# A change to a kernel

A Trainium2 kernel in raw Bass. Each change is traced through the code before it is run; then its result is given, and at the end why.

## The inputs

From the reference program:

~~~python
D_MODEL = 1024
BATCH = 1
SEQ = 512
DEPTH = 1
DEC_BATCH = 1
DEC_SEQ = 64
PAST_LEN = 128
CHUNK = 64
Q_BLOCK = 128
ROPE_THETA = 500000.0
EPS = 1e-6
H_A = 8
Q_LORA = 384
KV_LORA = 256
QK_NOPE = 64
QK_ROPE = 32
V_A = 128
MLA_SCALE = 1.0 / math.sqrt(QK_NOPE + QK_ROPE)
H_B = 8
D_B = 64
V_B = 2 * D_B
ROT_B = D_B // 4
DIFF_SCALE = 1.0 / math.sqrt(D_B)
N_GROUPS = 4
EXP_PER_GROUP = 8
N_EXPERTS = N_GROUPS * EXP_PER_GROUP
TOP_K_IN_GROUP = 2
D_EXPERT = 256
D_PLE = 256
IN_SIZES = (Q_LORA, KV_LORA, QK_ROPE, H_B * 2 * D_B, H_B * 2 * D_B, H_B * V_B, D_MODEL, D_MODEL)
IN_COLS = sum(IN_SIZES)
IN_OFFSETS = tuple(sum(IN_SIZES[:i + 1]) for i in range(len(IN_SIZES) - 1))
kernel_name = 'hybrid_mla_diffattn_hmoe_stream_step'
~~~

The reference program's inputs, by name, type and shape:

~~~text
x_prompt: float32 [1, 512, 1024]
x_sample: float32 [1, 64, 1024]
p_prompt: float32 [1, 1, 512, 256]
p_sample: float32 [1, 1, 64, 256]
cache_mla_ckv: float32 [1, 1, 128, 256]
cache_mla_krope: float32 [1, 1, 128, 32]
cache_diff_k: float32 [1, 1, 128, 8, 2, 64]
cache_diff_v: float32 [1, 1, 128, 8, 128]
g_mix: float32 [1, 1024]
w_in: float32 [1, 1024, 5792]
g_q_lat: float32 [1, 384]
w_uq: float32 [1, 384, 768]
g_kv_lat: float32 [1, 256]
w_uk: float32 [1, 256, 512]
w_uv: float32 [1, 256, 1024]
g_mla_qn: float32 [1, 64]
g_mla_qr: float32 [1, 32]
g_mla_kn: float32 [1, 64]
g_mla_kr: float32 [1, 32]
g_diff_q: float32 [1, 64]
g_diff_k: float32 [1, 64]
lambda_q1: float32 [1, 64]
lambda_k1: float32 [1, 64]
lambda_q2: float32 [1, 64]
lambda_k2: float32 [1, 64]
g_diff_sub: float32 [1, 128]
w_out: float32 [1, 1024, 1024]
g_ffn: float32 [1, 1024]
w_router_grp: float32 [1, 1024, 4]
b_router_grp: float32 [1, 4]
w_router_exp: float32 [1, 1024, 32]
b_router_exp: float32 [1, 32]
w_exp_in: float32 [1, 32, 1024, 512]
w_exp_out: float32 [1, 32, 256, 1024]
g_ple: float32 [1, 1024]
w_ple_gate: float32 [1, 1024, 1024]
w_ple_proj: float32 [1, 256, 1024]
~~~

## The kernel

This version passes the check below. Parts that the changes do not touch are left out, as marked.

~~~python
import math
from contextlib import ExitStack
import numpy as np
import concourse.bass as bass
from concourse import mybir
F32 = mybir.dt.float32
F32R = mybir.dt.float32r
I32 = mybir.dt.int32
U32 = mybir.dt.uint32
ACT = mybir.ActivationFunctionType
ALU = mybir.AluOpType
AX = mybir.AxisListType
P = 128
D = 1024
SEQ, DEC, PAST = 512, 64, 128
CHUNK = 64
PT = SEQ // P
TILES = PT + 1
ROWS = [P] * PT + [DEC]
TOK = TILES * P
# ... lines 21 to 24 left out
H = 8
QL, KVL, NOPE, RD = 384, 256, 64, 32
HD = NOPE + RD
MLA_SCALE = 1.0 / math.sqrt(HD)
DB = 64
VB = 128
# ... lines 31 to 33 left out
NG, EPG = 4, 8
NE = NG * EPG
DE = 256
DP = 256
SLOTS = P // 2
NBLK = NE + (2 * (SEQ + DEC) - 2) // SLOTS
MORE = -(-(SEQ + DEC) // SLOTS) - 1
REAL = SEQ + DEC
NASSIGN = 2 * REAL
# ... lines 43 to 45 left out
    def __init__(self, name, kind, src, col, width, kt, tiles, lhs, split, half=0):
        self.name, self.kind, self.src, self.col, self.width = name, kind, src, col, width
        self.kt, self.tiles, self.lhs, self.split, self.half = kt, tiles, lhs, split, half
def plan():
    columns, at = {}, 0
# ... lines 51 to 70 left out
def trunk(nc, a, o):
# ... lines 72 to 74 left out
    start = {id(ph): sum(len(x) for x in phases[:i]) for i, ph in enumerate(phases)}
    units = number([(i, t) for i, c in enumerate(items) for t in range(c.tiles)])
    granules = number([(i, g) for i, c in enumerate(items) if c.split for g in range(c.kt // 2)])
    normed = number([(i, t) for i, c in enumerate(items) if c.kind == "norm" for t in range(c.tiles)])
    normitems = number([i for i, c in enumerate(items) if c.kind == "norm"])
    RAW, RING = 3, 2
# ... lines 81 to 93 stand in the diff
        return 2 if c.name == "uk" else 1 if c.kind == "norm" else 0
    tgroups = [("x", t, s) for t in range(TILES) for s in range(2)]
# ... lines 96 to 108 left out
    with ExitStack() as ctx:
        def sb(name, shape, dt=F32, c=ctx):
            return c.enter_context(nc.sbuf_tensor(name, shape, dt))
        def sem(name):
            return ctx.enter_context(nc.semaphore(name))
        def dram(name, shape, dt=F32):
            return nc.dram_tensor(name, shape, dt, kind="Internal").ap()
        acc = ctx.enter_context(nc.psum_tensor("acc", [P, 6, 512], F32))
        tp = ctx.enter_context(nc.psum_tensor("tp", [P, 2, 512], F32))
        va_rows = dram("va_rows", [TOK + P, D])
        hn_rows = dram("hn_rows", [REAL, D])
        y_rows = dram("y_rows", [NASSIGN, D])
        pj_rows = dram("pj_rows", [TOK, D])
        ident = sb("ident", [P, P])
# ... lines 123 to 130 left out
        zs = sb("zs", [P, 6, 512])
# ... lines 132 to 157 left out
        lhi2 = sb("lhi2", [P, 8, TOK], F32R, c=halves2)
        llo2 = sb("llo2", [P, 8, TOK], F32R, c=halves2)
        halves2.close()
        early.close()
        h = sb("h", [P, TILES, D])
        src_row = sb("src_row", [P, PAIRS + 2], I32)
        dst_row = sb("dst_row", [P, PAIRS], I32)
        gate_of = sb("gate_of", [P, PAIRS])
        expert_of = sb("expert_of", [1, 2 * PAIRS + 2], I32)
        n_blocks = sb("n_blocks", [1, 2], I32)
# ... lines 168 to 206 stand in the diff
        r_z = [part(96, 48), part(144, 48)]
        ss_x, r_x = part(192, 5), part(200, 5)
# ... lines 209 to 211 left out
        pair = part(312, 2)
        ld_start, ld_const = sem("ld_start"), sem("ld_const")
        ld_x = [sem(f"ld_x{t}") for t in range(TILES)]
        ld_raw = [sem(f"ld_raw{s}") for s in range(RAW)]
# ... lines 216 to 219 left out
        z_done, z_copied = sem("z_done"), sem("z_copied")
        sq_done, ss_done, rstd_done, y_done = sem("sq_done"), sem("ss_done"), sem("rstd_done"), sem("y_done")
        t_done, t_copied, hi_copied, pt_copied = sem("t_done"), sem("t_copied"), sem("hi_copied"), sem("pt_copied")
# ... lines 223 to 239 left out
        def wait_group_copied(eng, key):
            if key in copied:
                eng.wait_ge(t_copied, copied[key] + 1)
            elif key[0] == "hn":
                eng.wait_ge(hn_copied, 2 * key[1] + key[2] + 1)
            else:
                eng.wait_ge(pt_copied, pt[key] + 1)
        def wait_bank_for(eng, key):
            if tg[key] >= 2:
                wait_group_copied(eng, tgroups[tg[key] - 2])
# ... lines 250 to 252 left out
            return sum(dmas_of(n) for n in range(i + 1) if items[n].tiles > t)
        def uses_zs(i):
# ... lines 255 to 261 stand in the diff
        def uv_tile(t):
            return raw[:, t // 2, t % 2, :]
        def kas(t):
            flat = [pr, prT, qz][max(t - 3, 0)][:, :, :, :].rearrange("p a b c -> p (a b c)")
            at = t * H * HD if t < 4 else 0
            return flat[:, at:at + H * HD]
        def wait_slot_free(eng, i, t):
            before = [n for n in range(i) if uses_zs(n) and items[n].tiles > t]
# ... lines 270 to 273 left out
            if c.kind == "norm" and c.name != "uk":
                eng.wait_ge(t_done, tg[(n, t, subs(n) - 1)] + 1)
            if c.name == "uk":
                eng.wait_ge(y_done, y_index[(n, t)] + 1)
            if c.kind in ("residual", "ple"):
                eng.wait_ge(y_done, y_index[(n, t)] + 1)
            if c.name == "proj":
                eng.wait_ge(pj_sent[t], 16)
            if out_count(n, t):
                eng.wait_ge(outz[t], 16 * out_count(n, t))
# ... lines 284 to 315 left out
        def wait_ring_free(eng, n):
# ... lines 317 to 319 left out
            if (i, g) in inner_granules:
                eng.wait_ge(w_used, inner_granules[(i, g)] + 1)
            else:
                eng.wait_ge(z_done, units[(i, items[i].tiles - 1)] + 1)
        def phase_items(ph):
            return range(start[id(ph)], start[id(ph)] + len(ph))
        ds = bass.ds
        ss_h, sum_h, r_h = part(368, 10), part(320, 5), part(328, 5)
        ss_f, r_f = part(336, 6), part(344, 5)
        h_sq, h_rstd, hn_done, hn_sent = sem("h_sq"), sem("h_rstd"), sem("hn_done"), sem("hn_sent")
        hn_copied = sem("hn_copied")
        ld_g, ld_late = sem("ld_g"), sem("ld_late")
        ones_set = sem("ones_set")
        logits_done, grp_shift, grp_exp, exp2_in, exp2_out = (
# ... lines 334 to 346 stand in the diff
        moe_done = sem("moe_done")
        ld_y, y_added, f_sq, f_rstd, fn_done, ld_p = (
# ... lines 349 to 362 stand in the diff
            for dst, src in ((w_r[:, :, 0:NG], a["w_rg"].rearrange("(k p) n -> p k n", p=P)),
                             (w_r[:, :, NG:NG + NE], a["w_re"].rearrange("(k p) n -> p k n", p=P)),
# ... lines 365 to 368 left out
                             (before[:, :], a["c_before"])):
                sp.dma_start(dst, src).then_inc(ld_late, 16)
# ... lines 371 to 384 stand in the diff
            sp.dma_start(grow[:, :], a["g_ple"].partition_broadcast(P)).then_inc(ld_g, 16)
            for i in (residual_last + 1, residual_last + 2):
                for t in range(TILES):
# ... lines 388 to 414 stand in the diff
                    sp.wait_ge(y_added, t - 2)
# ... lines 416 to 424 stand in the diff
            for t in range(TILES + 1):
                if t < TILES:
                    pe.wait_ge(hn_done, t + 1)
                    for s in range(2):
                        turn(("hn", t, s), [xn[:, t, j * P:j * P + P] for j in range(4 * s, 4 * s + 4)])
                if t == 0:
                    pe.wait_ge(ld_late, 16 * 7)
                    pe.wait_ge(z_copied, units[(residual_last + 2, TILES - 1)] + 1)
# ... lines 433 to 435 left out
                for k in range(8):
                    mm = pe.matmul(acc[:, t, 0:NG + NE], xnT[:, t % 2, k, :], w_r[:, k, :], start=(k == 0),
                                   stop=(k == 7))
                mm.then_inc(logits_done, 1)
# ... lines 440 to 442 left out
            mm = pe.matmul(ranks, before[:, :], R["hot"][:, :, :], start=True, stop=False)
            for u in range(TILES):
                left = TILES - u
                mm = pe.matmul(ranks[:, u + 1:, :], ones[:, :],
                               R["hot"][:, u, :].unsqueeze(1).broadcast_to([P, left, NE]), start=False,
                               stop=(u == TILES - 1))
            mm.then_inc(rank_done, 1)
            pe.wait_ge(plan_in, 1)
            for n in range(2 * TILES):
                mm = pe.matmul(acc[:, 0, 0:3 * PAIRS], R["in_block"][:, n, :], R["what"][:, n, :], start=(n == 0),
# ... lines 453 to 532 stand in the diff
                    act.wait_ge(t_done, tg[("hn", t, s)] + 1)
                    if t >= 2:
                        act.wait_ge(logits_done, t - 1)
                    act.activation(xnT[:, t % 2, 4 * s:4 * s + 4, :],
                                   tp[:, tg[("hn", t, s)] % 2, :].rearrange("p (k r) -> p k r", r=P),
                                   ACT.Copy).then_inc(hn_copied, 1)
            act.wait_ge(grp_shift, 1)
            act.activation(R["e_grp"], R["shifted"], ACT.Exp).then_inc(grp_exp, 1)
# ... lines 541 to 591 stand in the diff
                    if t:
                        act.wait_ge(f_sq, t)
                    act.activation(zs[:, 4:6, :].rearrange("p a b -> p (a b)"), h[:, t, :], ACT.Square,
# ... lines 595 to 598 left out
            run(ple, EARLY)
        R, at = {}, 0
# ... lines 601 to 621 left out
        at = base + TILES * NE
# ... lines 623 to 629 left out
        def late_vector(dve, link, halve_lo, split_lo, run):
# ... lines 631 to 703 left out
                ins = dve.tensor_reduce(R["slot"][:, j * TILES:j * TILES + TILES], R["hot1"][:, j, :, :], AX.X,
                                        ALU.add)
            link(ins)
            for j in range(2):
                ins = dve.tensor_tensor(R["slot"][:, j * TILES:j * TILES + TILES],
                                        R["slot"][:, j * TILES:j * TILES + TILES], token[:, :, 2], ALU.add)
# ... lines 710 to 715 left out
            link(dve.scalar_tensor_tensor(R["slot"], R["nge"], -float(P), R["slot"], ALU.mult, ALU.add))
            link(dve.tensor_scalar(R["slot"], R["slot"], float(P), None, ALU.add))
# ... lines 718 to 739 left out
            pl3 = acc[:, 0, 0:3 * PAIRS].rearrange("p (a b) -> p a b", b=PAIRS)
            dve.tensor_scalar(R["pl"][:, 0, :], pl3[:, 0, :], -1.0, 0.0, ALU.add, ALU.max)
            link(dve.tensor_scalar(R["pl"][:, 1, :], pl3[:, 1, :], 0.0, 4.0 * NASSIGN, ALU.is_equal, ALU.mult))
            link(dve.tensor_tensor(R["pl"][:, 1, :], pl3[:, 1, :], R["pl"][:, 1, :], ALU.add))
            link(dve.tensor_scalar(R["pl"][:, 1, :], R["pl"][:, 1, :], -1.0, None, ALU.add))
            dve.tensor_copy(gate_of[:, 0:PAIRS], pl3[:, 2, :])
            dve.tensor_copy(src_row[:, 0:PAIRS], R["pl"][:, 0, :])
# ... lines 747 to 800 stand in the diff
                    rows = ROWS[t]
                    if t == 0:
                        dve.wait_ge(ld_y[0], 16)
                        link(dve.tensor_tensor(h[0:rows, t, :], h[0:rows, t, :], ysum[0:rows, t, 1, :], ALU.add))
                    else:
                        dve.wait_ge(y_summed, t)
                    dve.tensor_tensor(h[0:rows, t, :], h[0:rows, t, :], ysum[0:rows, t % 3, 0, :],
                                      ALU.add).then_inc(y_added, 1)
                if 1 <= t <= TILES:
# ... lines 810 to 813 left out
                    dve.scalar_tensor_tensor(hp[:, u % 2, :], h[:, u, :], r_f[:, u:u + 1], grow[:, :], ALU.mult,
                                             ALU.mult).then_inc(fn_done, 1)
# ... lines 816 to 818 left out
            dve.wait_ge(ld_pj, 16)
            run(ple, EARLY)
        def late_gpsimd(pool, link, inverse_rms):
            pool.memset(ones[:, :], 1.0).then_inc(ones_set, 1)
            for t in range(TILES):
                pool.wait_ge(h_sq, TILES + t + 1)
                link(pool.tensor_tensor(sum_h[:, t:t + 1], ss_h[:, 2 * t:2 * t + 1], ss_h[:, 2 * t + 1:2 * t + 2],
                                        ALU.add))
# ... lines 827 to 870 stand in the diff
                    rows = ROWS[t]
# ... lines 872 to 874 left out
                    pool.tensor_tensor(ysum[0:rows, t % 3, 0, :], ysum[0:rows, t % 3, 0, :],
                                       ysum[0:rows, t % 3, 1, :], ALU.add).then_inc(y_summed, 1)
# ... lines 877 to 881 left out
            for t in range(TILES):
                pool.wait_ge(y_done, y_index[(ple_first + 1, t)] + 1)
# ... lines 884 to 890 left out
        def load_granule(sp, i, g):
            c, n = items[i], granules[(i, g)]
            if n >= RAW:
                sp.wait_ge(lo_done, n - RAW + 1)
            src = a[c.src].rearrange("(k p) n -> p k n", p=P)[:, 2 * g:2 * g + 2, c.col:c.col + c.width]
            sp.dma_start(raw[:, n % RAW, :, 0:c.width], src).then_inc(ld_raw[n % RAW], 16)
        @block.sync
        def _(sp):
            for t in range(TILES):
                sp.dma_start(gates[0:ROWS[t], t, 0:D], a["x"][t * P:t * P + ROWS[t], :]).then_inc(ld_x[t], 16)
                if t == 0:
                    sp.dma_start(grow[:, :], a["g_mix"].partition_broadcast(P)).then_inc(ld_start, 16)
                    sp.dma_start(ident[:, :], a["c_ident"]).then_inc(ld_start, 16)
# ... lines 904 to 918 left out
            every = [(i, g) for i in range(len(first)) for g in range(items[i].kt // 2)][2:]
# ... lines 920 to 945 left out
            rest = [(i, g) for i in phase_items(outp) for g in range(items[i].kt // 2)]
            for hd in range(H):
# ... lines 948 to 954 left out
                if hd == 1:
                    for i, g in rest[:RAW]:
                        load_granule(sp, i, g)
            sp.wait_ge(s_done["a"], H * TILES)
            for t in range(TILES):
                sp.dma_start(ptok[0:ROWS[t], t, :], a["p"][t * P:t * P + ROWS[t], :]).then_inc(ld_p, 16)
# ... lines 961 to 968 stand in the diff
                return [(j, P, j * P) for j in range(t + 1)]
            return [(CACHE, PAST, SEQ), (PT, DEC, SEQ + PAST)]
        @block.tensor
        def _(pe):
# ... lines 973 to 979 left out
            def multiply(i, between):
# ... lines 981 to 983 left out
                steps = c.kt // 2 if c.split else 1
                for g in range(steps):
                    if c.split:
                        pe.wait_ge(lo_done, granules[(i, g)] + 1)
                    for t in range(c.tiles):
                        bank = acc[:, t, 0:c.width]
                        rows = slice(t * P, t * P + P)
                        if g == 0:
                            if lo_name:
                                wait_group_copied(pe, (lo_name, t, 0 if lo_name == "pe" else 1))
                            before = [n for n in range(i) if items[n].tiles > t]
                            if before:
                                pe.wait_ge(z_copied, units[(before[-1], t)] + 1)
                        if c.split:
                            for k in range(2):
                                n = granules[(i, g)] % RING
                                kk = 2 * g + k
                                L, W = {"x": (lhi, llo), "pe": (phi, plo)}.get(lo_name, (lhi2, llo2)), (whi, wlo)
                                for x, w in ((0, 0), (0, 1), (1, 0)):
                                    mm = pe.matmul(bank, L[x][:, kk, rows], W[w][:, n, k, 0:c.width],
                                                   start=(kk == 0 and x + w == 0),
                                                   stop=(kk == c.kt - 1 and x == 1))
                        else:
                            L = {"q_lat": q_latT, "ckv": ckvT}[c.lhs]
                            W = {"w_uq": w_uq, "w_uk": w_uk, "w_uv": w_uv}[c.src]
                            for k in range(c.kt):
                                mm = pe.matmul(bank, L[:, k, rows], W[:, k, c.col:c.col + c.width],
# ... lines 1011 to 1054 left out
            def attention(ph, maps):
                name = "attn_" + ph
                def scores(n):
# ... lines 1058 to 1066 left out
                    for c in range(maps):
                        bank = score_bank(ph, n, c)
                        lhs = qz[:, n % QZ, c, 0:ROWS[t]] if ph == "b" else qT[:, hd, t * P:t * P + ROWS[t]]
# ... lines 1070 to 1150 left out
            def split_hi(i, g):
                c, n = items[i], granules[(i, g)]
                act.wait_ge(ld_raw[n % RAW], 16 * (n // RAW + 1))
                wait_ring_free(act, n)
                act.activation(whi[:, n % RING, :, 0:c.width], raw[:, n % RAW, :, 0:c.width],
                               ACT.Copy).then_inc(hi_done, 1)
# ... lines 1157 to 1295 left out
        def _(dve):
# ... lines 1297 to 1301 left out
            def split_lo(i, g):
                c, n = items[i], granules[(i, g)]
                dve.wait_ge(hi_done, n + 1)
                dve.tensor_tensor(wlo[:, n % RING, :, 0:c.width], raw[:, n % RAW, :, 0:c.width],
                                  whi[:, n % RING, :, 0:c.width].bitcast(F32), ALU.subtract).then_inc(lo_done, 1)
# ... lines 1307 to 1339 left out
            def sums_of(i):
# ... lines 1341 to 1349 left out
                for t in range(c.tiles):
                    dve.wait_ge(sq_done, y_norm[(i, t)] + 1)
                    at = t * total
# ... lines 1353 to 1365 left out
            def normalise(i, tiles):
# ... lines 1367 to 1372 left out
                for t in tiles:
# ... lines 1374 to 1388 left out
                    at = 0
# ... lines 1390 to 1411 left out
            def add_residual(i, t):
# ... lines 1413 to 1415 left out
                dve.wait_ge(z_copied, units[(i, t)] + 1)
                hh = h[:, t, 512 * items[i].half:512 * items[i].half + 512]
                dve.tensor_tensor(hh, hh, zs[:, t, :], ALU.add).then_inc(y_done, 1)
            def normalise_h():
                dve.wait_ge(ld_g, 16)
                for t in range(TILES + 2):
# ... lines 1422 to 1427 stand in the diff
            def finish(i, tiles):
                c = items[i]
                normalise(i, tiles)
                if c.kind == "residual" and i != residual_last:
                    for t in tiles:
                        add_residual(i, t)
                if c.kind == "ple":
                    for t in tiles:
                        cols = slice(512 * c.half, 512 * c.half + 512)
                        dve.wait_ge(z_copied, units[(i, t)] + 1)
                        link(dve.tensor_tensor(pj[:, t, cols], pj[:, t, cols], zs[:, t, :], ALU.mult))
                        dve.tensor_tensor(h[:, t, cols], h[:, t, cols], pj[:, t, cols], ALU.add).then_inc(y_done, 1)
            def run(ph, halved=0):
                ids = list(phase_items(ph))
                for i in ids + [ids[-1] + 1, ids[-1] + 2]:
                    done = halved if i == ids[0] else 0
                    steps = items[i].kt // 2 if i in ids and items[i].split else 0
# ... lines 1445 to 1669 left out
        half = r // 2
# ... lines 1671 to 1724 left out
~~~

## The check

Each version is built for the chip and then run in the instruction-level simulator with its race detector on. The run must end, and the outputs must be finite and agree with the reference within bounds. A version can fail by a data race, a semaphore race, a deadlock, NaN or inf, wrong values, a read of memory that it has not written, or a refusal by the build. The simulator fills memory that was never written with NaN and refuses most reads of bytes that still belong to an earlier tile. The race detector takes semaphore waits and drains, with what follows from them, as order. Queue order serves between TensorE's matmuls and transposes, except in the row-tile case below; on another engine it does not order a compute instruction's write after an earlier compute instruction's read, whatever the distance. It also counts as data races, when nothing orders them, two engines on one PSUM bank and 32-partition quadrant, reads included; two matmuls from different row tiles of one tiling mode into one bank and quadrant; and two Pool instructions in which different Q7 cores both read or both write the same 16 partitions, the cores being counted from each operand's start partition. A wait on an engine's compute instruction covers its earlier compute instructions. Most reads of SBUF or PSUM bytes last written under another tensor's name are refused, padding included.

## Change 1, to the kernel above

~~~diff
--- before.py
+++ after.py
@@ -81,13 +81,15 @@
     QZ = 3
     RSUM = 6
     DEFERRED = [range(0, 2), range(2, 4), range(4, TILES), range(0)]
-    EG, ERING = 12, 6
+    EG, SLOTS_E = 12, 30
+    PRELOADED = 13
     PAIRS = (NBLK + 1) // 2
+    FIXED = NE // 2
+    CHUNKS = EG // 2
     TILE_ORDER = [0, 3, 4, 2, 1]
     LAG = {"b": 3, "a": 4}
     NORM_AT = {3 * t + 2: t for t in range(TILES)}
     TURN_AT = {3 * t + 6: t for t in range(TILES)}
-    LATE_SLOT = 8
     EARLY = 2
     def subs(i):
         c = items[i]
@@ -168,39 +170,33 @@
         row_in = sb("row_in", [P, 1], I32)
         row_out = sb("row_out", [P, 1], I32)
         gate_in = sb("gate_in", [P, 1])
-        embed = ExitStack()
-        sb("first_slots", [P, LATE_SLOT, D], c=embed)
-        ptok = sb("ptok", [P, TILES, DP], c=embed)
-        phi = sb("phi", [P, 2, TOK], F32R, c=embed)
-        plo = sb("plo", [P, 2, TOK], F32R, c=embed)
-        embed.close()
-        raw_e = sb("raw_e", [P, EG, D])
+        xg = sb("xg", [P, 2, D])
+        xT = sb("xT", [P, 8, P])
+        gg = sb("gg", [P, DE])
+        gT = sb("gT", [P, 2, P])
         route = ExitStack()
-        xn = sb("xn", [P, TILES, D], c=route)
-        xnT = sb("xnT", [P, 2, 8, P], c=route)
+        sb("first_slots", [P, PRELOADED, D], c=route)
+        ptok = sb("ptok", [P, TILES, DP], c=route)
+        phi = sb("phi", [P, 2, TOK], F32R, c=route)
+        plo = sb("plo", [P, 2, TOK], F32R, c=route)
         w_r = sb("w_r", [P, 8, NG + NE], c=route)
         b_r = sb("b_r", [P, NG + NE], c=route)
         iota = sb("iota", [P, 320], c=route)
         token = sb("token", [P, TILES, 3], c=route)
         before = sb("before", [P, P], c=route)
         ones = sb("ones", [P, P], c=route)
+        xn = sb("xn", [P, TILES, D], c=route)
+        xnT = sb("xnT", [P, 2, 8, P], c=route)
         rt = sb("rt", [P, 3584], c=route)
         big = sb("big", [P, 2 * TILES * (P + PAIRS + 1)], c=route)
         route.close()
-        moe = ExitStack()
-        xg = sb("xg", [P, 2, D], c=moe)
-        ehi = sb("ehi", [P, ERING, D], F32R, c=moe)
-        elo = sb("elo", [P, ERING, D], F32R, c=moe)
-        xhi = sb("xhi", [P, 8, P], F32R, c=moe)
-        xlo = sb("xlo", [P, 8, P], F32R, c=moe)
-        gg = sb("gg", [P, DE], c=moe)
-        ghi = sb("ghi", [P, 2, P], F32R, c=moe)
-        glo = sb("glo", [P, 2, P], F32R, c=moe)
-        ye = zs[:, 0:2, :].rearrange("p a n -> p (a n)")
-        moe.close()
-        ysum = raw_e[:, 0:6, :].rearrange("p (b j) n -> p b j n", b=3)
+        raw_e = sb("raw_e", [P, SLOTS_E, D])
+        ye = [zs[:, 2 * j:2 * j + 2, :].rearrange("p a n -> p (a n)") for j in range(2)]
+        stage = [xg[:, 0, 0:512], xg[:, 0, 512:D], xg[:, 1, 0:512], xg[:, 1, 512:D],
+                 xT[:, 0:4, :].rearrange("p k r -> p (k r)")]
+        ysum = raw_e[:, 18:24, :].rearrange("p (b j) n -> p b j n", b=3)
         hp = xg
-        pj = raw_e[:, 6:6 + TILES, :]
+        pj = raw_e[:, 12:12 + TILES, :]
         def part(at, n):
             return small[:, at:at + n]
         ss_z = [part(0, 48), part(48, 48)]
@@ -255,7 +251,7 @@
             return items[i].kind in ("norm", "residual", "ple") or items[i].name == "dv" or (
                 items[i].name == "proj" and not items[i].half)
         def embed_tile(half, t):
-            return raw_e[:, t // 2, 512 * (t % 2):512 * (t % 2) + 512] if half else zs[:, t, :]
+            return stage[t] if half else zs[:, t, :]
         def deferred(i):
             ph = next(ph for ph in phases if i in phase_items(ph))
             return items[i].kind == "norm" and i + 2 in phase_items(ph) and not uses_zs(i + 1)
@@ -334,13 +330,14 @@
             sem("logits_done"), sem("grp_shift"), sem("grp_exp"), sem("exp2_in"), sem("exp2_out"))
         hot_done, rank_done, plan_in, plan_done, routed = (
             sem("hot_done"), sem("rank_done"), sem("plan_in"), sem("plan_done"), sem("routed"))
-        ld_e = [sem(f"ld_e{j}") for j in range(EG)]
-        ld_xg = sem("ld_xg")
-        hi_e, lo_e, used_e, t_e, thi_e, tlo_e = (sem("hi_e"), sem("lo_e"), sem("used_e"), sem("t_e"), sem("thi_e"),
-                                                 sem("tlo_e"))
-        silu_e, g_e, ya_e, yd_e, sent_e = sem("silu_e"), sem("g_e"), sem("ya_e"), sem("yd_e"), sem("sent_e")
-        tg_e, ghi_e, glo_e = sem("tg_e"), sem("ghi_e"), sem("glo_e")
-        gate_e, own_e, in_e = sem("gate_e"), sem("own_e"), sem("in_e")
+        ld_e = [sem(f"ld_e{j}") for j in range(SLOTS_E)]
+        ld_xg = [sem(f"ld_xg{j}") for j in range(2)]
+        used_e, t_e, xa_e, xd_e = sem("used_e"), sem("t_e"), sem("xa_e"), sem("xd_e")
+        silu_e, g_e, tg_e, gt_e = sem("silu_e"), sem("g_e"), sem("tg_e"), sem("gt_e")
+        ya_e, yd_e = sem("ya_e"), sem("yd_e")
+        sent_e = [sem(f"sent_e{j}") for j in range(2)]
+        ld_m, ld_xm, sent_m, gate_m, own_m, in_m = (sem("ld_m"), sem("ld_xm"), sem("sent_m"), sem("gate_m"),
+                                                    sem("own_m"), sem("in_m"))
         left_e = sem("left_e")
         sp_steps = sem("sp_steps")
         pool_steps = sem("pool_steps")
@@ -349,14 +346,28 @@
             [sem(f"ld_y{j}") for j in range(3)], sem("y_added"), sem("f_sq"), sem("f_rstd"), sem("fn_done"), sem("ld_p"))
         st_y, y_summed, ld_pj = sem("st_y"), sem("y_summed"), sem("ld_pj")
         pj_sent = [sem(f"pj_sent{t}") for t in range(TILES)]
-        ORDER = [(0, g) for g in range(4)] + [(1, g) for g in range(4)] + [(0, 4), (0, 5), (1, 4), (1, 5)]
         residual_last = start[id(outp)] + 1
         ple_first = start[id(ple)]
-        def each_pair(eng, n, pair):
-            with eng.Fori(0, NE // 2) as i:
-                pair(i)
+        def slot_of(n):
+            return n % SLOTS_E
+        def landed(n):
+            return 16 * (n // SLOTS_E + 1)
+        def chunk_used(n):
+            return CHUNKS * (n // EG) + (n % EG) // 2 + 1
+        def expert_tile(sp, e, q, slot, landing):
+            c = q // 2
+            if c < 4:
+                src = a["w_ei"][ds(e * D + 2 * c * P, 2 * P), :].rearrange("(p j) n -> p j n", j=2)
+                sp.dma_start(raw_e[:, slot, :].rearrange("p (j n) -> p j n", j=2), src).then_inc(landing, 16)
+            else:
+                sp.dma_start(raw_e[:, slot, :], a["w_eo"][ds(e * DE + (c - 4) * P, P), :]).then_inc(landing, 16)
+        def fixed_tile(sp, n):
+            if n >= SLOTS_E:
+                sp.wait_ge(used_e, chunk_used(n - SLOTS_E))
+            expert_tile(sp, 2 * (n // EG) + n % 2, n % EG, slot_of(n), ld_e[slot_of(n)])
+        def more_pairs(eng, n, pair):
             with eng.If(NE < n):
-                with eng.Fori(NE // 2, PAIRS) as i:
+                with eng.Fori(FIXED, PAIRS) as i:
                     with eng.If(i * 2 < n):
                         pair(i)
         def late_sync(sp):
@@ -371,14 +382,6 @@
             every = [(i, g) for i in phase_items(ple) for g in range(items[i].kt // 2)]
             for i, g in every[:RAW]:
                 load_granule(sp, i, g)
-            def load_expert(e, q):
-                g = ORDER[q][1]
-                if g < 4:
-                    sp.dma_start(raw_e[:, q, :].rearrange("p (k n) -> p k n", k=2),
-                                 a["w_ei"][ds(e * D + 2 * g * P, 2 * P), :].rearrange("(k p) n -> p k n", p=P)
-                                 ).then_inc(ld_e[q], 16)
-                else:
-                    sp.dma_start(raw_e[:, q, :], a["w_eo"][ds(e * DE + (g - 4) * P, P), :]).then_inc(ld_e[q], 16)
             for t in range(TILES):
                 sp.wait_ge(hn_done, t + 1)
                 sp.dma_start(hn_rows[t * P:t * P + ROWS[t], :], xn[0:ROWS[t], t, :]).then_inc(hn_sent, 16)
@@ -388,27 +391,25 @@
                     sp.wait_ge(z_copied, units[(i, t)] + 1)
                     sp.dma_start(pj_rows[t * P:t * P + P, 512 * items[i].half:512 * items[i].half + 512],
                                  embed_tile(items[i].half, t)).then_inc(pj_sent[t], 16)
+            sp.wait_ge(hn_sent, 16 * TILES)
             for t in range(TILES):
                 sp.wait_ge(pj_sent[t], 32)
-            for q in range(EG):
-                load_expert(ORDER[q][0], q)
             sp.wait_ge(routed, 1)
-            for i, g in every[RAW:RAW + EARLY]:
-                load_granule(sp, i, g)
+            for n in range(PRELOADED, EG * FIXED):
+                fixed_tile(sp, n)
+                if n == SLOTS_E:
+                    for i, g in every[RAW:RAW + EARLY]:
+                        load_granule(sp, i, g)
+            sp.wait_ge(used_e, chunk_used(EG * (FIXED - 2) - 1))
+            sp.dma_start(pj, pj_rows.rearrange("(t p) n -> p t n", p=P)).then_inc(ld_pj, 16)
             n = sp.value_load(n_blocks[0:1, 0:1], min_val=1, max_val=NBLK)
-            def load_pair(first_block, queue, before):
-                e = [sp.value_load(expert_of[0:1, ds(first_block + j, 1)], min_val=0, max_val=NE - 1)
-                     for j in range(2)]
-                for q in queue:
-                    before(q)
-                    load_expert(e[ORDER[q][0]], q)
             def pair(i):
-                def halved(q):
-                    sp.wait_ge(lo_e, i * EG + (q + 1))
-                with sp.If(i * 2 + 2 < n):
-                    load_pair(i * 2 + 2, range(EG), halved)
+                e = [sp.value_load(expert_of[0:1, ds(i * 2 + j, 1)], min_val=0, max_val=NE - 1) for j in range(2)]
+                sp.wait_ge(used_e, i * CHUNKS)
                 sp.sem_inc(sp_steps, 1)
-            each_pair(sp, n, pair)
+                for q in range(EG):
+                    expert_tile(sp, e[q % 2], q, q, ld_m)
+            more_pairs(sp, n, pair)
             sp.wait_ge(moe_done, 1)
             for t in range(TILES):
                 if t >= 3:
@@ -416,9 +417,6 @@
                 sp.dma_start(ysum[0:ROWS[t], t % 3, :, :],
                              y_rows.rearrange("(j n) d -> n j d", j=2)[t * P:t * P + ROWS[t], :, :]
                              ).then_inc(ld_y[t % 3], 16)
-            for t in range(TILES):
-                sp.wait_ge(pj_sent[t], 32)
-            sp.dma_start(pj, pj_rows.rearrange("(t p) n -> p t n", p=P)).then_inc(ld_pj, 16)
             for i, g in every[RAW + EARLY:]:
                 load_granule(sp, i, g)
         def late_tensor(pe, turn, run):
@@ -453,80 +451,78 @@
                                stop=(n == 2 * TILES - 1))
             mm.then_inc(plan_done, 1)
             pe.wait_ge(routed, 1)
+            def turn_tokens(j):
+                for s in range(2):
+                    for k in range(4):
+                        at = 2 * P * (2 * s + k // 2) + k % 2
+                        tr = pe.transpose(tp[:, s, k * P:k * P + P],
+                                          xg[:, j, at:2 * P * (2 * s + k // 2) + 2 * P:2], ident[:, :])
+                    tr.then_inc(t_e, 1)
+            def hidden(slots, before_chunk):
+                for c in range(4):
+                    before_chunk(c)
+                    for k in range(2):
+                        for b in range(2):
+                            rows = slice(SLOTS * b, SLOTS * b + SLOTS)
+                            mm = pe.matmul(acc[rows, 0, :], xT[:, 2 * c + k, rows],
+                                           raw_e[:, slots[2 * c + b], 512 * k:512 * k + 512],
+                                           start=(c == 0 and k == 0), stop=(c == 3 and k == 1))
+                    mm.then_inc(used_e, 1)
+            def turn_hidden():
+                for k in range(2):
+                    tr = pe.transpose(acc[:, 1, k * P:k * P + P], gg[:, k * P:k * P + P], ident[:, :])
+                tr.then_inc(tg_e, 1)
+            def outputs(slots, j, before_chunk):
+                for c in range(4, CHUNKS):
+                    before_chunk(c)
+                    for half in range(2):
+                        for b in range(2):
+                            rows = slice(SLOTS * b, SLOTS * b + SLOTS)
+                            mm = pe.matmul(acc[rows, 2 + 2 * j + half, :], gT[:, c - 4, rows],
+                                           raw_e[:, slots[2 * c + b], 512 * half:512 * half + 512],
+                                           start=(c == 4), stop=(c == CHUNKS - 1))
+                    mm.then_inc(used_e, 1)
+            pe.wait_ge(ld_xg[0], 16)
+            turn_tokens(0)
+            for i in range(FIXED):
+                slots = [slot_of(EG * i + q) for q in range(EG)]
+                def weights(c):
+                    for q in (2 * c, 2 * c + 1):
+                        pe.wait_ge(ld_e[slots[q]], landed(EG * i + q))
+                pe.wait_ge(xa_e, i + 1)
+                pe.wait_ge(xd_e, i + 1)
+                hidden(slots, weights)
+                if i + 1 < FIXED:
+                    pe.wait_ge(ld_xg[(i + 1) % 2], 16 * ((i + 1) // 2 + 1))
+                    turn_tokens((i + 1) % 2)
+                pe.wait_ge(g_e, i + 1)
+                turn_hidden()
+                pe.wait_ge(gt_e, i + 1)
+                if i >= 2:
+                    pe.wait_ge(ya_e, i - 1)
+                    pe.wait_ge(yd_e, i - 1)
+                outputs(slots, i % 2, weights)
             n = pe.value_load(n_blocks[0:1, 0:1], min_val=1, max_val=NBLK)
-            def turn_tokens(s):
-                for j in range(4):
-                    k = 4 * s + j
-                    tr = pe.transpose(tp[:, s, j * P:j * P + P], xg[:, 0, k * P:k * P + P], ident[:, :])
-                tr.then_inc(t_e, 1)
-            pe.wait_ge(ld_xg, 16)
-            for s in range(2):
-                turn_tokens(s)
-            pe.wait_ge(tlo_e, 2)
             def pair(i):
-                def product(q, out, lhs, n0, n1, first_, last_):
-                    for x, w in ((0, 0), (0, 1), (1, 0)):
-                        mm = pe.matmul(out, lhs[x], (ehi, elo)[w][:, q % ERING, n0:n1],
-                                       start=(first_ and x + w == 0), stop=(last_ and x == 1))
-                    return mm
-                def hidden(b):
-                    for g in range(4):
-                        q = 4 * b + g
-                        pe.wait_ge(lo_e, i * EG + (q + 1))
-                        for k in range(2):
-                            kk = 2 * g + k
-                            mm = product(q, acc[:, b, :], (xhi[:, kk, :], xlo[:, kk, :]), 512 * k,
-                                         512 * k + 512, kk == 0, kk == 7)
-                        mm.then_inc(used_e, 1)
-                def outputs(b):
-                    for k in range(2):
-                        q = 8 + 2 * b + k
-                        pe.wait_ge(lo_e, i * EG + (q + 1))
-                        for half in range(2):
-                            mm = product(q, acc[:, 2 + 2 * b + half, :], (ghi[:, k, :], glo[:, k, :]),
-                                         512 * half, 512 * half + 512, k == 0, k == 1)
-                        mm.then_inc(used_e, 1)
-                pe.wait_ge(tlo_e, i * 2 + 2)
-                hidden(0)
-                hidden(1)
-                with pe.If(i * 2 + 2 < n):
-                    pe.wait_ge(ld_xg, i * 16 + 32)
-                    for s in range(2):
-                        turn_tokens(s)
-                pe.wait_ge(g_e, i * 2 + 2)
-                pe.wait_ge(ya_e, i * 2 + 2)
-                pe.wait_ge(yd_e, i * 2 + 2)
-                for j in range(2):
-                    tr = pe.transpose(acc[:, 4, j * P:j * P + P], gg[:, j * P:j * P + P], ident[:, :])
-                tr.then_inc(tg_e, 1)
-                pe.wait_ge(glo_e, i + 1)
-                outputs(0)
-                outputs(1)
-            each_pair(pe, n, pair)
+                pe.wait_ge(ld_xm, i * 16 - 16 * (FIXED - 1))
+                turn_tokens(0)
+                pe.wait_ge(xa_e, i + 1)
+                pe.wait_ge(xd_e, i + 1)
+                pe.wait_ge(ld_m, i * (16 * EG) - 16 * EG * (FIXED - 1))
+                hidden(range(EG), lambda c: None)
+                pe.wait_ge(g_e, i + 1)
+                turn_hidden()
+                pe.wait_ge(gt_e, i + 1)
+                pe.wait_ge(ya_e, i)
+                pe.wait_ge(yd_e, i)
+                outputs(range(EG), 0, lambda c: None)
+            more_pairs(pe, n, pair)
             pe.wait_ge(moe_done, 1)
             for t in range(TILES):
                 pe.wait_ge(fn_done, t + 1)
                 for s in range(2):
                     turn(("hp", t, s), [hp[:, t % 2, j * P:j * P + P] for j in range(4 * s, 4 * s + 4)])
             run(ple)
-        def steps_of_pair(split, turned, hidden, turned_g, result, another):
-            for q in (6, 7, 8):
-                split(q)
-            hidden(0)
-            for q in (9, 10, 11):
-                split(q)
-            hidden(1)
-            turned_g()
-            with another():
-                for s in range(2):
-                    turned(s)
-                for q in range(4):
-                    split(q, 1)
-            result(0)
-            with another():
-                for q in range(4, ERING):
-                    split(q, 1)
-            result(1)
         def late_scalar(act, link, halve_hi, split_hi, run):
             for t in range(TILES):
                 for s in range(2):
@@ -541,51 +537,43 @@
             act.wait_ge(exp2_in, 1)
             act.activation(R["e2"], R["d2"], ACT.Exp).then_inc(exp2_out, 1)
             act.wait_ge(routed, 1)
-            act.wait_ge(hn_sent, 16 * TILES)
+            for t in range(TILES):
+                act.wait_ge(pj_sent[t], 32)
+            def tokens(i):
+                act.wait_ge(t_e, i * 2 + 1)
+                act.activation(xT[:, 0:4, :], tp[:, 0, :].rearrange("p (k r) -> p k r", r=P),
+                               ACT.Copy).then_inc(xa_e, 1)
+            def silu(i):
+                act.wait_ge(used_e, i * CHUNKS + 4)
+                act.activation(gg[:, :], acc[:, 0, 0:DE], ACT.Silu).then_inc(silu_e, 1)
+            def turned_hidden(i):
+                act.wait_ge(tg_e, i + 1)
+                act.activation(gT[:, :, :], acc[:, 1, 0:DE].rearrange("p (k r) -> p k r", r=P),
+                               ACT.Copy).then_inc(gt_e, 1)
+            def result(i, j, gate):
+                act.wait_ge(used_e, i * CHUNKS + CHUNKS)
+                act.activation(ye[j][:, 0:512], acc[:, 2 + 2 * j, :], ACT.Copy, scale=gate).then_inc(ya_e, 1)
+            tokens(0)
+            for i in range(FIXED):
+                silu(i)
+                if i + 1 < FIXED:
+                    tokens(i + 1)
+                turned_hidden(i)
+                if i >= 2:
+                    act.wait_ge(sent_e[i % 2], 16 * (i // 2))
+                result(i, i % 2, gate_of[:, i:i + 1])
+                if i < EARLY:
+                    split_hi(ple_first, i)
             n = act.value_load(n_blocks[0:1, 0:1], min_val=1, max_val=NBLK)
-            def halve_weights(q):
-                act.activation(ehi[:, q % ERING, :], raw_e[:, q, :], ACT.Copy).then_inc(hi_e, 1)
-            def halve_tokens(s):
-                act.activation(xhi[:, 4 * s:4 * s + 4, :], tp[:, s, :].rearrange("p (k r) -> p k r", r=P),
-                               ACT.Copy).then_inc(thi_e, 1)
-            for q in range(2):
-                act.wait_ge(ld_e[q], 16)
-                halve_weights(q)
-            for g in range(EARLY):
-                split_hi(ple_first, g)
-            for s in range(2):
-                act.wait_ge(t_e, s + 1)
-                halve_tokens(s)
-            for q in range(2, ERING):
-                act.wait_ge(ld_e[q], 16)
-                halve_weights(q)
             def pair(i):
-                def split(q, next_=0):
-                    act.wait_ge(ld_e[q], i * 16 + 16 * (1 + next_))
-                    act.wait_ge(used_e, i * EG + (EG * next_ + q - ERING + 1))
-                    halve_weights(q)
-                def turned(s):
-                    act.wait_ge(t_e, i * 2 + (s + 3))
-                    halve_tokens(s)
-                def silu(b):
-                    act.wait_ge(used_e, i * EG + (4 * b + 4))
-                    rows = slice(SLOTS * b, SLOTS * b + SLOTS)
-                    act.activation(gg[rows, :], acc[rows, b, 0:DE], ACT.Silu).then_inc(silu_e, 1)
-                def turned_g():
-                    act.wait_ge(tg_e, i + 1)
-                    act.activation(ghi[:, :, :], acc[:, 4, 0:DE].rearrange("p (k r) -> p k r", r=P),
-                                   ACT.Copy).then_inc(ghi_e, 1)
-                def result(b):
-                    act.wait_ge(used_e, i * EG + (2 * b + 10))
-                    act.wait_ge(gate_e, i + 1)
-                    act.wait_ge(left_e, i + 1)
-                    rows = slice(SLOTS * b, SLOTS * b + SLOTS)
-                    act.activation(ye[rows, 0:512], acc[rows, 2 + 2 * b, :], ACT.Copy,
-                                   scale=gate_in[rows, :]).then_inc(ya_e, 1)
-                steps_of_pair(split, turned, silu, turned_g, result, lambda: act.If(i * 2 + 2 < n))
-            each_pair(act, n, pair)
+                tokens(i)
+                silu(i)
+                turned_hidden(i)
+                act.wait_ge(gate_m, i - (FIXED - 1))
+                act.wait_ge(left_e, i - (FIXED - 1))
+                result(i, 0, gate_in[:, :])
+            more_pairs(act, n, pair)
             act.activation(ss_f[0:1, TILES:TILES + 1], neghalf[0:1, 0:1], ACT.Square)
-            act.wait_ge(pj_sent[4], 32)
             for t in range(TILES + 2):
                 if t < TILES:
                     act.wait_ge(y_added, t + 1)
@@ -747,54 +735,39 @@
             dve.tensor_copy(dst_row[:, 0:PAIRS], R["pl"][:, 1, :])
             dve.memset(expert_of[:, NBLK:2 * PAIRS + 2], 0)
             link(dve.memset(src_row[:, PAIRS:PAIRS + 2], 0))
-            dve.sem_inc(ya_e, 2)
-            dve.sem_inc(yd_e, 2)
             dve.sem_inc(routed, 1)
+            for t in range(TILES):
+                dve.wait_ge(pj_sent[t], 32)
+            def tokens(i):
+                dve.wait_ge(t_e, i * 2 + 2)
+                dve.tensor_copy(xT[:, 4:8, :], tp[:, 1, :].rearrange("p (k r) -> p k r", r=P)).then_inc(xd_e, 1)
+            def product(i):
+                dve.wait_ge(silu_e, i + 1)
+                dve.tensor_tensor(gg[:, :], acc[:, 0, DE:2 * DE], gg[:, :], ALU.mult).then_inc(g_e, 1)
+            def result(i, j, gate):
+                dve.wait_ge(used_e, i * CHUNKS + CHUNKS)
+                dve.tensor_scalar(ye[j][:, 512:D], acc[:, 3 + 2 * j, :], gate, None, ALU.mult).then_inc(yd_e, 1)
+            tokens(0)
+            for i in range(FIXED):
+                product(i)
+                if i + 1 < FIXED:
+                    tokens(i + 1)
+                if i >= 2:
+                    dve.wait_ge(sent_e[i % 2], 16 * (i // 2))
+                result(i, i % 2, gate_of[:, i:i + 1])
+                if i < EARLY:
+                    split_lo(ple_first, i)
             n = dve.value_load(n_blocks[0:1, 0:1], min_val=1, max_val=NBLK)
-            def halve_weights(q):
-                dve.tensor_tensor(elo[:, q % ERING, :], raw_e[:, q, :], ehi[:, q % ERING, :].bitcast(F32),
-                                  ALU.subtract).then_inc(lo_e, 1)
-            def halve_tokens(s):
-                dve.tensor_tensor(xlo[:, 4 * s:4 * s + 4, :], tp[:, s, :].rearrange("p (k r) -> p k r", r=P),
-                                  xhi[:, 4 * s:4 * s + 4, :].bitcast(F32), ALU.subtract).then_inc(tlo_e, 1)
-            for q in range(2):
-                dve.wait_ge(hi_e, q + 1)
-                halve_weights(q)
-            for g in range(EARLY):
-                split_lo(ple_first, g)
-            for s in range(2):
-                dve.wait_ge(thi_e, s + 1)
-                halve_tokens(s)
-            for q in range(2, ERING):
-                dve.wait_ge(hi_e, q + 1)
-                halve_weights(q)
             def pair(i):
-                def split(q, next_=0):
-                    dve.wait_ge(hi_e, i * EG + (EG * next_ + q + 1))
-                    halve_weights(q)
-                def turned(s):
-                    dve.wait_ge(thi_e, i * 2 + (s + 3))
-                    halve_tokens(s)
-                def product(b):
-                    dve.wait_ge(silu_e, i * 2 + (b + 1))
-                    rows = slice(SLOTS * b, SLOTS * b + SLOTS)
-                    dve.tensor_tensor(gg[rows, :], acc[rows, b, DE:2 * DE], gg[rows, :], ALU.mult).then_inc(g_e, 1)
-                def turned_g():
-                    dve.wait_ge(ghi_e, i + 1)
-                    dve.tensor_tensor(glo[:, :, :], acc[:, 4, 0:DE].rearrange("p (k r) -> p k r", r=P),
-                                      ghi[:, :, :].bitcast(F32), ALU.subtract).then_inc(glo_e, 1)
-                def result(b):
-                    dve.wait_ge(used_e, i * EG + (2 * b + 10))
-                    dve.wait_ge(left_e, i + 1)
-                    dve.wait_ge(gate_e, i + 1)
-                    rows = slice(SLOTS * b, SLOTS * b + SLOTS)
-                    dve.tensor_scalar(ye[rows, 512:D], acc[rows, 3 + 2 * b, :], gate_in[rows, :], None,
-                                      ALU.mult).then_inc(yd_e, 1)
-                dve.wait_ge(ya_e, i * 2 + 2)
-                dve.wait_ge(yd_e, i * 2 + 2)
-                dve.tensor_copy(gate_in[:, :], gate_of[:, ds(i, 1)]).then_inc(gate_e, 1)
-                steps_of_pair(split, turned, product, turned_g, result, lambda: dve.If(i * 2 + 2 < n))
-            each_pair(dve, n, pair)
+                dve.wait_ge(ya_e, i)
+                dve.wait_ge(yd_e, i)
+                dve.tensor_copy(gate_in[:, :], gate_of[:, ds(i, 1)]).then_inc(gate_m, 1)
+                tokens(i)
+                product(i)
+                dve.wait_ge(gate_m, i - (FIXED - 1))
+                dve.wait_ge(left_e, i - (FIXED - 1))
+                result(i, 0, gate_in[:, :])
+            more_pairs(dve, n, pair)
             dve.wait_ge(ld_g, 32)
             for t in range(TILES + 2):
                 if t < TILES:
@@ -827,44 +800,46 @@
                 inverse_rms(r_h[:, t:t + 1], sum_h[:, t:t + 1], 1, D).then_inc(h_rstd, 1)
                 pool.wait_ge(h_rstd, t + 1)
             pool.wait_ge(hn_sent, 16 * TILES)
-            for t in range(4):
+            for t in range(TILES):
                 pool.wait_ge(pj_sent[t], 32)
+            pool.wait_ge(routed, 1)
+            def gather(i):
+                pool.indirect_dma_start(xg[:, i % 2, :], None, hn_rows,
+                                        bass.IndirectOffsetOnAxis(ap=src_row[:, i:i + 1], axis=0)
+                                        ).then_inc(ld_xg[i % 2], 16)
+            gather(0)
+            gather(1)
+            for i in range(FIXED):
+                if i + 2 < FIXED:
+                    pool.wait_ge(t_e, 2 * i + 2)
+                    gather(i + 2)
+                pool.wait_ge(ya_e, i + 1)
+                pool.wait_ge(yd_e, i + 1)
+                pool.indirect_dma_start(y_rows, bass.IndirectOffsetOnAxis(ap=dst_row[:, i:i + 1], axis=0),
+                                        ye[i % 2], None, bounds_check=NASSIGN - 1,
+                                        oob_is_err=False).then_inc(sent_e[i % 2], 16)
+            for j in range(2):
+                pool.wait_ge(sent_e[j], 16 * (FIXED // 2))
             pool.sem_inc(left_e, 1)
-            pool.wait_ge(routed, 1)
             n = pool.value_load(n_blocks[0:1, 0:1], min_val=1, max_val=NBLK)
-            pool.tensor_copy(row_in[:, :], src_row[:, 0:1]).then_inc(in_e, 1)
-            pool.wait_ge(in_e, 1)
-            def gather():
+            def pair(i):
+                pool.tensor_copy(row_in[:, :], src_row[:, ds(i, 1)]).then_inc(in_m, 1)
+                pool.wait_ge(in_m, i - (FIXED - 1))
+                pool.wait_ge(t_e, i * 2)
+                pool.sem_inc(pool_steps, 1)
                 pool.indirect_dma_start(xg[:, 0, :], None, hn_rows,
-                                        bass.IndirectOffsetOnAxis(ap=row_in[:, :], axis=0)).then_inc(ld_xg, 16)
-            gather()
-            pool.wait_ge(ld_xg, 16)
-            pool.tensor_copy(row_in[:, :], src_row[:, 1:2]).then_inc(in_e, 1)
-            pool.wait_ge(in_e, 2)
-            pool.wait_ge(t_e, 2)
-            gather()
-            def pair(i):
-                with pool.If(i * 2 + 4 < n):
-                    pool.wait_ge(t_e, i * 2 + 4)
-                    pool.wait_ge(ld_xg, i * 16 + 32)
-                    pool.sem_inc(pool_steps, 1)
-                    pool.tensor_copy(row_in[:, :], src_row[:, ds(i + 2, 1)]).then_inc(in_e, 1)
-                    pool.wait_ge(in_e, i + 3)
-                    pool.sem_inc(pool_steps, 1)
-                    gather()
-                pool.tensor_copy(row_out[:, :], dst_row[:, ds(i, 1)]).then_inc(own_e, 1)
-                pool.wait_ge(own_e, i + 1)
-                pool.wait_ge(ya_e, i * 2 + 4)
-                pool.wait_ge(yd_e, i * 2 + 4)
+                                        bass.IndirectOffsetOnAxis(ap=row_in[:, :], axis=0)).then_inc(ld_xm, 16)
+                pool.tensor_copy(row_out[:, :], dst_row[:, ds(i, 1)]).then_inc(own_m, 1)
+                pool.wait_ge(own_m, i - (FIXED - 1))
+                pool.wait_ge(ya_e, i + 1)
+                pool.wait_ge(yd_e, i + 1)
                 pool.sem_inc(pool_steps, 1)
                 pool.indirect_dma_start(y_rows, bass.IndirectOffsetOnAxis(ap=row_out[:, :], axis=0),
-                                        ye, None, bounds_check=NASSIGN - 1,
-                                        oob_is_err=False).then_inc(sent_e, 16)
-                pool.wait_ge(sent_e, i * 16 + 16)
+                                        ye[0], None, bounds_check=NASSIGN - 1,
+                                        oob_is_err=False).then_inc(sent_m, 16)
+                pool.wait_ge(sent_m, i * 16 - 16 * (FIXED - 1))
                 pool.sem_inc(left_e, 1)
-            each_pair(pool, n, pair)
-            steps = (n + 1) // 2
-            pool.wait_ge(sent_e, steps * 16)
+            more_pairs(pool, n, pair)
             pool.sem_inc(moe_done, 1)
             for t in range(TILES + 1):
                 if t < TILES:
@@ -961,8 +936,10 @@
             sp.wait_ge(t_copied, copied[("merged", TILE_ORDER[-1], 1)] + 1)
             for t in range(TILES):
                 sp.dma_start(h[0:ROWS[t], t, :], a["x"][t * P:t * P + ROWS[t], :]).then_inc(ld_h, 16)
-            for i, g in rest[RAW:]:
+            for n, (i, g) in enumerate(rest[RAW:]):
                 load_granule(sp, i, g)
+                for tile in range(2 * n, min(2 * n + 2, PRELOADED)):
+                    fixed_tile(sp, tile)
             late_sync(sp)
         def key_tiles(t):
             if t < PT:
@@ -1422,6 +1399,7 @@
                     if t < TILES:
                         add_residual(residual_last, t)
                     if t >= 2:
+                        dve.wait_ge(z_done, units[(residual_last, TILES - 1)] + 1)
                         dve.wait_ge(h_rstd, t - 1)
                         dve.scalar_tensor_tensor(xn[:, t - 2, :], h[:, t - 2, :], r_h[:, t - 2:t - 1], grow[:, :],
                                                  ALU.mult, ALU.mult).then_inc(hn_done, 1)
~~~

### Trace

1. The diff, hunk by hunk.
 - Constants: `EG, SLOTS_E = 12, 30`, `PRELOADED = 13`, `FIXED` = 16, `CHUNKS` = 6.
 - Allocation: `xg`, `xT`, `gg`, `gT` come first. `first_slots`, `ptok`, `phi`, `plo`, small tables, `xn`, `xnT`, `rt`, `big` follow, overlaid by a 30-slot `raw_e`. `ehi`/`elo`, `xhi`/`xlo`, `ghi`/`glo` go. `ysum` becomes slots 18..23, `pj` slots 12..16.
 - `embed_tile`: half 1 goes to `stage`, views of `xg` and `xT`.
 - Semaphores and helpers: 30 `ld_e`, pairs of `ld_xg` and `sent_e`, and `_m` semaphores for the dynamic pairs.
 - SP: static tile loads, early `pj`, dynamic loads on `ld_m`.
 - PE, ACT, DVE, Pool: 16 unrolled pairs, then a dynamic loop.
 - SP outp phase: preloads between granules.
 - `normalise_h`: a new `z_done` wait before `xn`.

2. Layout of weights against tokens. Tile c has row 256c+2p+j at partition p. `turn_tokens` takes columns 256c+j, step 2, 128 of them, into block 2c+j. `hidden` multiplies `xT[:, 2c+k, rows]` by columns 512k, so the contraction indices agree. Expert b takes `slots[2c+b]`, and `fixed_tile` loads expert 2(n//12)+n%2; these agree too. Each b writes 64 partitions from 0 or 64, in separate quadrants, so its own start flag clears its own bits. Both use all 128 rows, so no row tiles differ.

3. Are tiles 10..12 ever loaded? Late loading starts at 13, and the preload issues two tiles per granule in `rest[RAW:]`. The two residual items have kt 8: eight granules, five after RAW, giving only tiles 0..9. But `residual_last` is start+1, and the two proj items at `residual_last + 1` and `+ 2` run before the experts with `phi` [P,2,TOK], kt 2. If they belong to outp there are ten granules, seven after RAW, and `min(2n+2, 13)` reaches 13 exactly. The plan lines are left out; the printed indices fit this, so no deadlock is established.

4. PE handshakes. Pair 0: `used_e` reaches 4 after hidden and 6 after outputs; `silu` waits 4, `result` 6. Pair 7: 46 and 48. Pair 15: 94 and 96. Bank 0 is rewritten only after `g_e` of the pair before; bank 1 after `gt_e`; banks 2+2j and 3+2j after `ya_e`/`yd_e` i-1, which is result i-2. ACT reads bank 2+2j and DVE 3+2j. `tp` is refilled after `xa_e`/`xd_e` i+1. Could `xT` be overwritten while hidden(i) reads it? The transposes of i+1 follow hidden(i) on PE, and the Trainium skill's TensorE page says matmuls complete in program order, so `t_e` covers it.

5. Slots and `ye`. n=30 waits `used_e` 1, n=191 reuses 161 and waits 6*13+2+1=81. `ye` result 2 waits `sent_e[0]` 16, result 15 waits `sent_e[1]` 112. Gather i+2 waits t_e 2i+2. Each in-flight DMA has its own semaphore, as the Trainium skill's DMA page demands of shared counts. `ld_m` is shared by twelve loads but awaited at its full 192.

6. Dynamic pairs, i=16. SP waits `used_e` 96; PE waits `ld_m` 192, `ld_xm` 16 and `xa_e` 17; ACT and DVE wait `gate_m` 1 and `left_e` 1; all incremented. ACT does not get `left_e` 1 before both `sent_e` reach 128. No cycle appears.

7. `pj`. It is loaded once `used_e` reaches chunk_used(167)=84. Slots 12..16 are last used by n=162..166, in pair 13, and dynamic pairs use 0..11. That closes it.

8. EARLY granules. After n=30, SP waits for `lo_done` of the first split, made by DVE after result 0; tiles 0..30 are already issued. Result 1 needs tiles up to 23. The chain ends.

9. Addresses from the start of `xg`: 14336 bytes of `xg`..`gT`; `first_slots` to 67584; `ptok`, `phi`, `plo` to 82944; the five small tables and `ones` to about 86604; `xn` to about 107084. `raw_e` runs 14336..137216. A total against the limit cannot be formed.

10. Which bytes does the new wait protect? `dve.wait_ge(z_done, units[(residual_last, TILES - 1)] + 1)` waits for PE to end the residual product, whose SBUF reads are `whi`, `wlo`, `lhi2`, `llo2`. `whi`/`wlo` serve later phases too, so what `xn` can overlap is `lhi2`/`llo2`, 40960 bytes together, in the closed `halves2`/`early`. The order of allocation supports this: small tables loaded without such a wait now stand below `xn`. As the preloads, `ptok`, `phi` and the tables must stay clear of the halves, an overlap with `xn` starts at about 86604 or later and before 107084.

11. Who writes these halves later? `L ... .get(lo_name, (lhi2, llo2))` makes them the operand for the `hp` groups of `run(ple)` also. `ysum` at slots 18..23 is 14336+73728=88064 to 112640. Any 40960-byte range starting in 86604..107084 meets it. The old `ysum`, 0..24576 from the same base, lay below.

12. Does some wait order the two? SP loads `ysum` tile 3 after `y_added` 1 and tile 4 after 2. DVE issues `fn_done` for tile 0 at loop step 1, PE turns `hp` tile 0 then, and the halves are copied out of `tp`. With two `tp` banks, turning tile 1 needs tile 0's copies, and two `hp` buffers make tile 2 wait on tile 0's turn. So `lhi2` columns of tile 0, spread over all eight k blocks, are written while `ysum` tiles 3 and 4 are loaded and read. Waits on `y_added` and `fn_done` do not order later `ysum` tiles against these writes. The copy lines themselves are left out, so the exact step is not visible.

13. `stage`, `hp`, `gate_of`. `pj_sent` 32 is awaited by ACT, DVE and Pool before `xg`, `xT` or `zs` is rewritten. ACT reads `gate_of` after `routed`, which follows a linked memset behind the copies. Legal and ordered.

14. Weighing. The expert pipeline closes at each count. The open place is `ysum` in bytes that the new `z_done` wait indicates belong to `lhi2`/`llo2`, refilled during the last stage while `ysum` is live. The base address is not printed, so this is likely and not certain; a data race between the half copies and the `ysum` transfers is forecast.

Verdict before the run: it fails with a data race (chance of passing: 46 in 100).

### Result

The version failed with a data race.

~~~text
RaceCondition: Single-core race (core 0)
WRITE(lhi2) without proper synchronization with prior op READ(raw_e) which is Pool instruction #318, but this WRITE is only synchronized with Pool instructions through #315.
Prior Instruction I-10539 :  PL TensorTensor wait:S[ld_y0]>=32 out=[dt.float32@raw_e_set+18432:[[30720, 128], [1, 1024]]] in=[dt.float32@raw_e_set+18432:[[30720, 128], [1, 1024]], dt.float32@raw_e_set+19456:[[30720, 128], [1, 1024]]] op=AluOpType.add  update:S[y_summed]++1
Current Instruction I-7419 : ACT Activation wait:S[t_done]>=171 out=[dt.float32r@lhi2_set:[[5120, 128], [640, 4], [1, 128]]] in=[dt.float32@tp_set:[[1024, 128], [1, 512]], 0, 1, 0] func=ActivationFunctionType.Copy  update:S[hi_copied]++1
~~~

## Trying a fix

Steps 10 to 12 found it: Pool's `ysum` add at `raw_e` element 18432 (slot 18, `ld_y0` 32, tile 3) shares bytes with ACT's `lhi2` copy for `hp`. `y_summed` need not precede that copy. `ysum` needs slots clear of the halves; slots 0..5 also leave `pj` alone.

~~~diff
--- before.py
+++ after.py
@@ -195,5 +195,5 @@
         stage = [xg[:, 0, 0:512], xg[:, 0, 512:D], xg[:, 1, 0:512], xg[:, 1, 512:D],
                  xT[:, 0:4, :].rearrange("p k r -> p (k r)")]
-        ysum = raw_e[:, 18:24, :].rearrange("p (b j) n -> p b j n", b=3)
+        ysum = raw_e[:, 0:6, :].rearrange("p (b j) n -> p b j n", b=3)
         hp = xg
         pj = raw_e[:, 12:12 + TILES, :]
~~~

Slots 0..5 cover bytes 14336..38912 from `xg`, inside the range that the passing kernel gave to `raw_e` during the last stage, and clear of `pj` in 12..16. `moe_done` follows the last `used_e`, dynamic pairs included, so refilling them is ordered. Allocation and counts stay the same. The remaining risk is that `pj`, ending at 83968, meets a half; the tables loaded early just above 82944 make that unlikely. A different hidden fault could still show. Chance of passing: 87 in 100.

The patched version passed the check.

The run confirms that slots 0..5 are clear of the later writes that the check sees, `pj` included; the patched version was not run on a chip. The patch cures the fault: it moves the buffers, adds no wait and gives up no overlap of work. That the early tables keep `pj` off the halves rested on left-out allocation lines; the run bears out only that no conflict arose.

## Why change 1 failed

The deciding rule, that unordered accesses to shared bytes race when at least one of them is a write, comes from the check. In the first kernel `ysum` was slots 0 to 5 at the old, lower base, bytes 0 to 24576 from where `xg` now starts, clear of the halves. A chip would be exposed too (not run): the Trainium skill's overview says that engines synchronize only through semaphores, so either buffer may be overwritten.

The trace in hindsight. The forecast was right. Steps 10 to 12 decided it: the new `z_done` wait hinted that `xn` overlies the halves. That base was inferred, since the lines before `lhi2` are left out; the message confirms the overlap for `lhi2` alone. Step 14's "the half copies and the `ysum` transfers" is looser than the report, whose prior operation is Pool's add, not the DMA; step 12's "loaded and read" covers it. Step 3 rested on unseen plan lines; the pass of the patched version settles its tiles 10 to 12. The recounted numbers hold: 84 in step 7, 81 and 112 in step 5, 137216 in step 9.

To carry over. When a view such as `ysum` moves to other slots of an overlaid tensor, compute its new byte range and compare it with every closed-scope tensor, like `lhi2`, that a later phase reads or writes while the view is live. Where bytes are shared and at least one access is a write, the accesses must be ordered, as by a wait or an explicit drain, or the view must lie elsewhere.
